# A change to a kernel

A Trainium2 kernel in Tile. Each change is traced through the code before it is run; then its result is given, and at the end why.

## The inputs

From the reference program:

~~~python
D_MODEL = 1024
BATCH = 1
SEQ = 1024
DEPTH = 1
DEC_BATCH = 8
DEC_SEQ = 8
PAST_LEN = 4096
PAGE_SIZE = 128
HEAD_DIM = 64
ATTN_W = D_MODEL // 2
CONV_W = D_MODEL // 4
POOL_W = D_MODEL - ATTN_W - CONV_W
MIX_W = ATTN_W + CONV_W + POOL_W
N_Q_HEADS = ATTN_W // HEAD_DIM
N_KV_HEADS = 2
Q_PER_KV = N_Q_HEADS // N_KV_HEADS
KV_W = N_KV_HEADS * HEAD_DIM
N_BRANCH = 3
CONV_HEADS = CONV_W // HEAD_DIM
CONV_K = 3
CONV_BUF = CONV_K - 1
POOL_WINDOWS = (2, 4, 8, 16)
POOL_GROUPS = len(POOL_WINDOWS)
POOL_GW = POOL_W // POOL_GROUPS
POOL_BUF = max(POOL_WINDOWS) - 1
CMP_BLOCK = 32
CMP_STRIDE = 16
SLC_BLOCK = 64
N_SLC = 16
WINDOW = 512
SLC_QBLOCK = 64
WIN_QBLOCK = 128
FFN_HIDDEN = -(-(8 * D_MODEL) // (3 * 256)) * 256
IN_WIDTHS = (ATTN_W,) + (KV_W,) * 6 + (N_Q_HEADS * N_BRANCH,) + (CONV_W,) * 3 + (POOL_W,)
IN_W = sum(IN_WIDTHS)
IN_SPLITS = tuple(np.cumsum(IN_WIDTHS)[:-1].tolist())
EPS = 1e-6
NEG = -1e30
FORCE = 1e4
ATTN_SCALE = HEAD_DIM ** -0.5
~~~

The reference program's inputs, by name, type and shape:

~~~text
x_prompt: float32 [1, 1024, 1024]
x_sample: float32 [8, 8, 1024]
cache_nsa_kv: float32 [1, 320, 128, 4, 2, 64]
state_win_kv: float32 [1, 8, 512, 2, 2, 64]
state_conv: float32 [1, 8, 2, 256]
state_pool: float32 [1, 8, 15, 256]
page_table: int32 [8, 32]
c_prompt: float32 [1, 1024]
c_sample: float32 [8, 1024]
norm_mix: float32 [1, 1024]
norm_ffn: float32 [1, 1024]
w_ada: float32 [1, 1024, 6144]
b_ada: float32 [1, 6144]
w_in: float32 [1, 1024, 2328]
w_out: float32 [1, 1024, 1024]
q_norm: float32 [1, 64]
k_norm: float32 [1, 3, 64]
cmp_pe: float32 [1, 2, 32, 64]
cmp_w1: float32 [1, 2, 2048, 64]
cmp_w2: float32 [1, 2, 64, 64]
conv_w: float32 [1, 3, 256]
conv_bias: float32 [1, 256]
pool_w: float32 [1, 4, 64, 64]
pool_scale: float32 [1, 256]
w_up: float32 [1, 1024, 5632]
w_down: float32 [1, 2816, 1024]
~~~

## The kernel

This version passes the check below. Parts that the changes do not touch are left out, as marked.

~~~python
from contextlib import ExitStack
import concourse.bass as bass
import concourse.tile as tile
from concourse import mybir
from concourse._compat import with_exitstack
F32 = mybir.dt.float32
F32R = mybir.dt.float32r
BF16 = mybir.dt.bfloat16
I32 = mybir.dt.int32
AF = mybir.ActivationFunctionType
OP = mybir.AluOpType
AX = mybir.AxisListType
PSUM = bass.MemoryType.PSUM
DRAM = bass.MemoryType.DRAM
P = 128
D = 1024
KT = D // P
SEQ = 1024
NB = 8
NT = 8
NS = NB * NT
T = SEQ + NS
# ... lines 23 to 36 left out
NEG = -1e30
FORCE = 1e4
MARGIN = 1.2
AHEAD = 2000
# ... lines 41 to 47 stand in the diff
ORDER = ["q0", "q1", "q2", "q3", "ks", "kw", "kc", "vc", "cg0", "ch0", "bg0", "cg1", "ch1", "bg1", "p0", "p1"]
OUT_SHAPES = {
    "yT": (P, KT, T),
    "kcvcT": (P, 2, T),
# ... lines 52 to 59 left out
class Kernel:
    def __init__(self, ctx, tc, ins, outs):
# ... lines 62 to 64 left out
        self.table = None
        self.tasks = []
    def use(self, eng, cost, ready=0.0, table=None):
        if table is not None and table != self.table:
            self.table = table
            cost += 1.3
        self.t[eng] = max(self.t[eng], ready) + cost
        return self.t[eng]
    def spawn(self, prio, gen):
        self.tasks.append([prio if callable(prio) else lambda: prio, 0.0, gen])
    def run(self, *tasks):
        for prio, gen in tasks:
# ... lines 77 to 83 stand in the diff
            try:
                task[1] = next(task[2]) or 0.0
            except StopIteration:
                self.tasks.remove(task)
    def hold(self, test):
        n = 0
        while not test():
            n += 1
            assert n < 100000
            yield self.t["pe"] + 0.25
# ... lines 94 to 138 left out
    def combine(self, out, a, b, op, n, ready=0.0, eng=None):
        cost = {"dve": 0.06 + n * 0.00107, "pool": 0.06 + n * 0.0023}
        if eng is None:
            eng = min(cost, key=lambda e: max(self.t[e], ready) + cost[e])
# ... lines 143 to 157 left out
    def pool(self, name, side="right", **kw):
        return self.tc.tile_pool(name=name, bufs=1, side=side, reuse_waits="tile", **kw)
    def constants(self):
        nc, i = self.nc, self.i
        c = self.ctx.enter_context(self.pool("const", "left"))
        self.c = c
        self.dram = self.ctx.enter_context(self.tc.tile_pool(name="dram", bufs=1, space=DRAM))
# ... lines 165 to 168 left out
        self.pt = c.tile([1, NB * PAGES], I32, name="pt")
# ... lines 170 to 186 left out
        self.w2 = load("w2", [P, 64])
# ... lines 188 to 202 left out
    def pool_counts(self):
        nc, c = self.nc, self.c
        with self.pool("ctmp") as tp:
            pc = tp.tile([P, 16], F32, name="pc")
            nc.gpsimd.iota(pc, pattern=[[1, 16]], base=1, channel_multiplier=0, allow_small_or_imprecise_dtypes=True)
            pm = tp.tile([P, 2, 16], F32, name="pm")
# ... lines 209 to 212 left out
    def masks(self, c):
        nc = self.nc
        with self.pool("ctmp") as tp:
            z = tp.tile([P, P], F32, name="z")
            nc.gpsimd.memset(z, 0.0)
            def mask(out, n, pattern, base, cm, op):
                m = tp.tile([P, P], F32, name="m", bufs=3)
# ... lines 220 to 222 left out
            self.m_slc = c.tile([P, SEQ], BF16, name="m_slc")
            nc.gpsimd.memset(self.m_slc, 0.0)
            mask(self.m_slc[:, SEQ - P:], P, [[-1, P]], 0, 1, OP.is_ge)
# ... lines 226 to 228 left out
            nc.vector.tensor_copy(self.m_edge[:, 4 * P:], self.m_slc[:, SEQ - P:])
            self.m_cmp = c.tile([P, 63], BF16, name="m_cmp")
            nc.gpsimd.memset(self.m_cmp, 0.0)
            mask(self.m_cmp[:, 55:], 8, [[-16, 8]], -15, 1, OP.is_ge)
            self.rowok = c.tile([P, 1], F32, name="rowok")
# ... lines 234 to 266 stand in the diff
        w = tp.tile([P, 8], F32, name="w")
        nc.gpsimd.iota(w, pattern=[[1, 8]], base=0, channel_multiplier=0, allow_small_or_imprecise_dtypes=True)
        self.m_win = c.tile([P, 512], BF16, name="m_win")
# ... lines 270 to 276 stand in the diff
        nc.vector.tensor_scalar(self.sel.rearrange("a p r -> a (p r)"), si.rearrange("a p b g t -> a (p b g t)"),
                                0.0, None, op0=OP.is_equal)
        hi = tp.tile([P, 8], F32, name="hi")
        for b2 in range(2):
            nc.gpsimd.iota(hi[64 * b2:64 * b2 + 64], pattern=[[-8, 8]], base=0, channel_multiplier=1,
                           allow_small_or_imprecise_dtypes=True)
        hg = tp.tile([P, 8], F32, name="hg")
# ... lines 284 to 286 left out
    def square_sum(self, pool, ss, x, k, n, ready, width=384, eng="dve"):
# ... lines 288 to 290 left out
        r = self.use("act", 0.09 + n * 0.00084, ready, table="silu")
# ... lines 292 to 294 left out
    def ordered(self, eng, f):
        with self.tc.issue_after(self.order[eng].ins) if eng in self.order else ExitStack():
            self.order[eng] = f()
        return self.order[eng]
    def front(self, h, np_, ap, tp):
# ... lines 300 to 304 left out
        X = lambda dst, src: self.ordered("sp", lambda: nc.sync.dma_start(dst, src))
        w = [tp.tile([P, KT, 280], F32R, name="wt_" + z) for z in ("hi", "lo")]
# ... lines 307 to 309 left out
        A(self.sc, ct, AF.Silu)
        x = [tp.tile([P, KT, 384], F32, name="x0"),
# ... lines 312 to 316 left out
        work = lambda: np_.tile([P, 384], F32, name="n_t", bufs=2)
        size = [384, 384, SEQ - CHUNKS[2][0]]
# ... lines 319 to 348 left out
        def square(c, k):
            n = CHUNKS[c][1]
            t = ss if k == 0 else work()[:, :n]
# ... lines 352 to 361 left out
        def sums(c):
# ... lines 363 to 365 left out
            A(rt[c], m[:, 0:3], AF.Sqrt, bias=self.eps[:, 0:1])
# ... lines 367 to 381 left out
        def hi2(c, k):
            A(h[c][0][:, k, :size[c]], x[c][:, k, :size[c]], AF.Identity, bias=sh[:, k, 0:1])
# ... lines 384 to 393 left out
        def out(j, acc):
            r = rt[j // 3][:, j % 3:j % 3 + 1]
            A(self.vt[:, j, 0:256], acc[:, 0:256], AF.Copy, scale=r)
            A(self.gates[:, j, :], acc[:, 256:280], AF.Copy, scale=r)
# ... lines 398 to 426 left out
        for k in range(KT):
            A(w[0][:, k], raw[k // 4][:, k % 4], AF.Copy, scale=s[:, k, 0:1])
# ... lines 429 to 465 left out
        v = x[2][:, :, SEQ - CHUNKS[2][0]:]
# ... lines 467 to 491 left out
        part = work()[:, 0:280]
# ... lines 493 to 496 left out
        A(self.vt[64:128, 8, 0:256], acc[64:128, 0:256], AF.Copy)
# ... lines 498 to 507 left out
        for d, a, n in ((self.vt, 0, 256), (self.gates, 256, 24)):
            V("scalar_tensor_tensor", d[:, 0:8], m[:, None, a:a + n].to_broadcast([P, 8, n]), float(D // 32), d[:, 0:8],
              op0=OP.mult, op1=OP.add)
        nc.gpsimd.dma_start(self.o["vtok"][0:8].rearrange("j p f -> p j f"), self.vt[:, 0:8])
        nc.gpsimd.dma_start(self.o["vtok"][8, 64:128], self.vt[64:128, 8])
        A(self.gates, self.gates, AF.Sigmoid)
        self.table = "sigmoid"
    def compress_setup(self, pool):
# ... lines 516 to 530 left out
        self.give("b", self.use("dve", 0.1, self.t["pe"]))
        self.pec = self.c.tile([P, 1], F32, name="pec")
        pv = pool.tile([P, 1], F32, name="pe_v")
        nc.vector.tensor_copy(pv[0:64], pa[64:128, 1:2])
# ... lines 535 to 540 stand in the diff
    def gather(self, dst, name, b, p0, n, share=0):
        nc = self.nc
        E = mybir.EngineType
        for eng, et, a, m in ((nc.sync, E.SP, 0, n - share), (nc.gpsimd, E.Pool, n - share, share)):
            if m:
                _, regs = nc.values_load_multi_w_load_instructions(
                    self.pt[0:1, b * PAGES + p0 + a:b * PAGES + p0 + a + m], engines=[et], min_val=0,
                    max_val=NPOOL - 1, skip_runtime_bounds_check_because="page tables hold page numbers of the pool")
# ... lines 549 to 556 left out
    def compress(self, pool, batches, ahead):
        nc = self.nc
        last = batches[-1] * 4 + 3 + ahead
        yield from self.hold(lambda: self.tok_last)
        if not self.compressing:
            self.compressing = True
            yield from self.hold(lambda: self.w_load)
            yield from self.compress_setup(pool)
        for b in batches:
            yield from self.hold(lambda: self.post_free)
            self.post_free = False
            vt = self.pair256(0)
            pre = self.pair256(1)
            nc.vector.memset(pre[:, :, 255:256], 0.0)
            for half in range(2):
                uv = (yield from self.bank_of("S")).rearrange("p (v n) -> p v n", v=2)
                for q in range(2):
# ... lines 574 to 578 left out
                    with self.tc.issue_after(self.tok_last.ins) if i < 2 else ExitStack():
# ... lines 580 to 587 left out
                r = self.compress_evac(uv, vt, pre, half)
            self.spawn(0, self.compress_post(pool, b, vt, pre, r))
# ... lines 590 to 592 left out
    def compress_evac(self, uv, vt, pre, half, n=16):
# ... lines 594 to 596 left out
        vg = vt.rearrange("p g (n c) -> p g n c", c=8)[:, :, dst]
        nc.scalar.activation(vg[0:64], src[64:128, 0], AF.Copy)
        nc.scalar.activation(vg[64:128], src[0:64, 1], AF.Copy)
        pg = pre.rearrange("p g (n c) -> p g n c", c=8)[:, :, dst]
# ... lines 601 to 605 left out
    def compress_prompt(self, pool):
        nc = self.nc
        yield from self.hold(lambda: self.cmp_done == EARLY)
        raw = self.stream_tile()
        dst = raw.rearrange("p n (v k g c) -> p v g n k c", v=2, k=KT, g=2)
        src = self.kcv[:, :, 0:SEQ].rearrange("p v (n c k q) -> p v q n k c", n=8, c=8, k=KT)
# ... lines 612 to 617 left out
        yield from self.hold(lambda: self.post_free)
        self.post_free = False
        vt = self.pair256(0)
        pre = self.pair256(1)
        uv = (yield from self.bank_of("S")).rearrange("p (v n) -> p v n", v=2)
        rv = raw.rearrange("p n (v k c) -> p v k n c", v=2, k=KT)
        for kv in range(2):
            for k in range(KT):
                self.mm(uv[:, kv, 0:P], self.w1[:, kv * KT + k, :], rv[:, kv, k], k == 0, k == KT - 1)
        r = self.compress_evac(uv[:, :, 0:P], vt, pre, 0, 8)
# ... lines 628 to 637 stand in the diff
        o = []
        for t in self.cmp_tags:
            o.append((yield from self.bank_of(t)))
        for kv in range(2):
            s = slice(64 * kv, 64 * kv + 64)
            for g in range(2):
                self.mm(o[kv][64 * g:64 * g + 64, 0:w], self.w2[s, :], vt[s, g, 0:w], True, True)
# ... lines 645 to 658 left out
        if b is None:
            self.tr(m[0:w, 256:256 + P], vc)
            nc.vector.tensor_copy(self.vcp, m[0:w, 256:256 + P])
            key, f = self.kcp, lambda a: a
        else:
# ... lines 664 to 667 left out
            key, f = kv[:, :, 0:P], lambda a: a.rearrange("p (h c) -> p h c", h=2)
        self.use("dve", 0.35, self.t["pe"])
        nc.scalar.activation(sq, m[:, 0:w], AF.Sqrt, bias=self.eps[:, 0:1])
        r = self.use("act", 0.4, self.t["pe"], table="sqrt")
        self.give(self.cmp_tags[0], r)
        nc.vector.reciprocal(sq, sq)
        nc.vector.scalar_tensor_tensor(key, f(ko), self.kgain[:, 0:1], f(sq), op0=OP.mult, op1=OP.mult)
# ... lines 675 to 680 left out
    def weights(self, pool, srcs, bufs=2, raw_bufs=2, lo_eng="dve"):
# ... lines 682 to 719 left out
    def head_norm(self, pool, out, acc, n, gain, tag="b", done=None):
        nc = self.nc
        with self.tc.high_priority(offset=AHEAD):
# ... lines 723 to 726 left out
        with self.tc.high_priority(offset=AHEAD):
            self.last_mean = self.mm(m[:, :n], self.mean_h, sq[:, :n], True, True)
            self.last_sqrt = nc.scalar.activation(sq[:, :n], m[:, :n], AF.Sqrt, bias=self.eps[:, 0:1])
            r = self.use("act", 0.09 + n * 0.00084, self.t["pe"], table="sqrt")
# ... lines 731 to 737 left out
    def conv_steps(self, pool, j):
        nc = self.nc
        u = pool.tile([P, 2 + SEQ], F32, name="u")
# ... lines 741 to 751 left out
        def ch_(ch, acc):
            c0, n = CHUNKS[ch]
            np_ = min(n, SEQ - c0)
# ... lines 755 to 765 left out
            if ch == 2:
                nc.gpsimd.dma_start(self.o["convP"][:, j], u[:, SEQ:SEQ + 2])
# ... lines 768 to 774 left out
    def pooling_steps(self, pool, j):
# ... lines 776 to 781 left out
        L = 15 + SEQ
        E = L + NB * 23
        e = pool.tile([P, E], F32, name="pe_x")
# ... lines 785 to 787 left out
        def step(ch, acc):
            c0, n = CHUNKS[ch]
            np_ = min(n, SEQ - c0)
# ... lines 791 to 794 left out
            if ch == 2:
                self.spawn(0, finish(r))
        def finish(r):
            nc.gpsimd.dma_start(self.o["poolP"][:, j], e[:, SEQ:SEQ + 15])
            nc.gpsimd.dma_start(self.o["poolS"][:, j], es[:, :, 8:23])
            s = pool.tile([P, E], F32, name="pe_s")
            s2 = pool.tile([P, E], F32, name="pe_s2")
            def double(dst, src, sh, rows):
                nc.vector.tensor_tensor(dst[rows, sh:], src[rows, sh:], src[rows, :E - sh], op=OP.add)
# ... lines 804 to 823 left out
            for c0, n in CHUNKS:
                m = self.bank()
                np_ = min(n, SEQ - c0)
# ... lines 827 to 829 left out
                y = pool.tile([P, 384], F32, name="py")
                nc.scalar.activation(y[:, :n], m[:, :n], AF.Copy, scale=self.poolsc[:, j:j + 1])
# ... lines 832 to 835 left out
    def input_projection(self, h):
        nc = self.nc
        zp_ = self.pool("zout", "left")
        zp = zp_.__enter__()
        self.vt = zp.tile([P, 9, 256], F32, name="vt_")
# ... lines 841 to 843 left out
        norm_, ada_, tok_ = self.pool("norm"), self.pool("ada"), self.pool("tok", "left")
# ... lines 845 to 851 left out
        zq_ = self.pool("zq", "left")
# ... lines 853 to 855 left out
        self.ada2 = self.pool("ada2", "left")
        self.ada_pool = self.ada2.__enter__()
        with self.pool("z", "left") as z:
            load, split, get = self.weights(z, [self.i["win"][ORDER.index(n)] for n in order], raw_bufs=2, bufs=2)
            def tiles(names, step):
                for nm in names:
                    w = get()
                    load()
                    for ch, (c0, n) in enumerate(CHUNKS):
                        yield max(w[2], max(self.h_at[ch]))
                        if nm in PINNED:
                            heads = self.heads
                            acc = self.project(w, h, ch, n, None, range(KT // 2))
                            yield from self.hold(lambda: self.heads > heads)
# ... lines 870 to 879 left out
            def qk(nm, ch, acc, c0, n):
# ... lines 881 to 886 left out
                self.spawn(0, self.head_norm(hn, out, acc, n, gain, done=done))
# ... lines 888 to 901 left out
            self.spawn(0.6, self.up_weights_ahead())
            self.spawn(0.5, self.late_ada())
# ... lines 904 to 906 left out
            self.spawn(lambda: 0.9 if self.octets <= PACE * (self.z_steps - z0) else 1.5, self.compress_more())
# ... lines 908 to 913 left out
            with self.pool("pooling") as pl:
                self.pooled = 0
                for j, names in ((0, ["ks"]), (1, ["kw"])):
# ... lines 917 to 919 left out
                    yield from self.hold(lambda: self.pooled > j)
            yield from self.hold(lambda: self.formed == AHEAD_W)
            yield from tiles(["q0", "q1", "q2", "q3"], qk)
            yield from self.hold(lambda: self.prompt_at and self.heads == 18 and 5 in self.ada_at)
            hn_.__exit__(None, None, None)
        self.ada2.__exit__(None, None, None)
    def up_weights_ahead(self):
# ... lines 927 to 930 left out
        slot = 0
        for j in range(AHEAD_W):
            yield from self.hold(lambda: self.z_steps >= UNIT_STEPS[j])
# ... lines 934 to 1000 left out
    def key_stacks(self):
        nc = self.nc
        for j in range(2):
            kh, kl = self.K[j]
            for a, n, src in ((64, SEQ, self.ksw[:, j, 0:SEQ]), (0, 64, self.kcp)):
                self.stacks_at = self.split(kh[:, a:a + n], kl[:, a:a + n], src, n, eng="pool" if j else "dve")
                yield max(self.t["dve"], self.t["act"]) - 1.0
    def prompt_attention(self, pool):
        units = [(j, half, br) for j in range(8) for half in range(2) for br in ("slc", "win")]
        self.acc = None
        yield self.stacks_at
        for u, (j, half, br) in enumerate(units):
# ... lines 1013 to 1019 stand in the diff
        self.qs = [pool.tile([P, 4, P], F32R, name=x, bufs=2) for x in ("qh", "ql")]
        self.split(*self.qs, self.q[:, :, j * P:(j + 1) * P], 512)
    def scores(self, pool, u, j, half, br):
        nc, qs = self.nc, self.qs
        nc_ = 8 * j + 7
# ... lines 1025 to 1028 left out
        if br == "slc":
            kj, off = 0, (0 if j < 7 else 64)
            seg = [(1, 64 - off, ns)] + ([(0, 0, nc_)] if j < 7 else [])
            lo, hi, mask, m0 = off, 64 + ns, self.m_slc, SEQ - ns - 64
        else:
# ... lines 1034 to 1036 left out
            mask, m0 = (self.m_edge, -64 - w0) if j >= 4 else (self.m_slc, SEQ - ns - 64)
# ... lines 1038 to 1042 left out
            if a == 0:
                parts.append((1, 0, 0, nc_, zc))
            banks.append(([(a, 0, b - a)], parts))
        if br == "win" and j == 7:
# ... lines 1047 to 1053 stand in the diff
            r = 2 * half + hl
            st = pool.tile([P, 2, 2, 4], F32, name="st", bufs=6)
            t = [0.0, 0.0]
            for x, (pieces, parts) in enumerate(banks):
# ... lines 1058 to 1064 left out
                for g in range(2):
                    t[g] = self.t["pe"] + 0.1
                    for (y, col, p0, n, mk) in parts:
                        z = x if y == 0 else 0
                        self.last_evac = nc.vector.tensor_tensor_reduce(out=Pt[:, 2 * g + hl, col:col + n], in0=S[g][:, p0:p0 + n], in1=mk,
                                                       scale=-1.0, scalar=3e38, op0=OP.add, op1=OP.min,
# ... lines 1071 to 1076 left out
            for y, (b, col, n) in enumerate(seg):
                sy = st[:, :, y]
                for g in range(2):
                    Ps = Pt[:, 2 * g + hl, col:col + n]
                    nc.scalar.activation(Ps, Ps, AF.Exp, scale=-1.0, bias=sy[:, g, 0:1], accum_out=sy[:, g, 1:2])
                    ta = self.use("act", 0.14 + n * 0.00042, t[g] + 0.1, table="exp")
# ... lines 1083 to 1088 left out
                for g in range(2):
                    Ps = Pt[:, 2 * g + hl, col:col + n]
# ... lines 1091 to 1096 left out
        self.spawn(0, self.values(pool, u, j, half, br, Pt, seg, ready + 1.2))
    def values(self, pool, u, j, half, br, Pt, seg, ready):
        nc = self.nc
        w0 = max(0, j - 4)
        tiles = []
        for (b, col, n) in seg:
            if b == 0:
                tiles.append((col, n, [self.vcp[0:n, 64 * g:64 * g + 64] for g in range(2)]))
            else:
                for t in range(n // P):
                    kt = t + (w0 if b == 2 else 0)
                    vo = 0 if b == 1 else P
                    tiles.append((col + t * P, P, [self.vt[:, kt, vo + 64 * g:vo + 64 * g + 64] for g in range(2)]))
        yield ready
        yield from self.hold(lambda: self.v_done == u)
        if br == "slc":
# ... lines 1113 to 1116 left out
        def pv():
            pt, _, some = q.pop(0)
            self.together([lambda x=x, n=n, v=v, col=col, g=g: self.mm(
                A[64 * g:64 * g + 64, 0:256], v[g], pt[:n, x, 2 * g:2 * g + 2],
                br == "slc" and col == tiles[0][0], br == "win" and col == last)
                for x, (col, n, v) in enumerate(some) for g in range(2)])
        full = [v for v in tiles if v[1] == P]
        for some in [full[x:x + 2] for x in range(0, len(full), 2)] + [[v] for v in tiles if v[1] < P]:
            pt = pool.tile([P, 2, 4, P], F32, name="pt", bufs=2)
            k, n = len(some), some[0][1]
            if n < P:
                tr = yield from self.bank_of("S")
                self.together([lambda h=h: self.tr(tr[:n, h * P:(h + 1) * P], Pt[:, h, some[0][0]:some[0][0] + n])
# ... lines 1130 to 1132 left out
            else:
# ... lines 1134 to 1136 left out
                self.together([lambda x=x, h=h, z=z: self.tr(
                    tr[z][:, 256 * x + 64 * h:256 * x + 64 * h + 64],
                    Pt[64 * z:64 * z + 64, h, some[x][0]:some[x][0] + P], self.ident[64 * z:64 * z + 64, 64 * z:64 * z + 64])
# ... lines 1140 to 1152 left out
        if br == "win":
# ... lines 1154 to 1157 left out
        self.v_done = u + 1
    def sample_setup(self, pool):
# ... lines 1160 to 1162 left out
        for g in range(2):
            s = slice(64 * g, 64 * g + 64)
            nc.vector.tensor_copy(
                self.qb[s].rearrange("p b (g r t) -> p g b r t", g=2, r=4)[:, g],
                self.q[s, :, SEQ:].rearrange("p r (b t) -> p b r t", t=NT))
        self.kn = pool.tile([P, 2, 64], F32, name="kn")
        nc.vector.tensor_copy(self.kn, self.ksw[:, :, SEQ:])
# ... lines 1170 to 1172 left out
    def sample_select(self, pool, p, st):
# ... lines 1174 to 1179 left out
        yield from self.hold(lambda: self.cmp_done >= 2 * p + 2 and self.selected == p)
        for b2 in range(2):
            t = pool.tile([P, 2, 256], F32, name="kvc", bufs=2)
# ... lines 1183 to 1193 left out
        pc = pool.tile([P, 257], F32, name="pc")
        nc.vector.memset(pc[:, 0:1], 0.0)
        nc.vector.memset(pc[:, 256:257], 0.0)
        nc.scalar.activation(pc[:, 1:256], S[:, 0:NCMP], AF.Exp, bias=m0[:, 0:1], accum_out=m0[:, 1:2])
        sn = pool.tile([P, 2, 64], F32, name="sn", bufs=2)
        for j, x in enumerate((8, 10)):
            nc.vector.tensor_tensor_reduce(out=sn[:, j], in0=S2[:, 64 * j:64 * j + 64], in1=self.m_new[:, p],
                                           scale=-1.0, scalar=3e38, op0=OP.add, op1=OP.min, accum_out=nm[:, x:x + 1])
        for j, x in enumerate((8, 10)):
            nc.scalar.activation(sn[:, j], sn[:, j], AF.Exp, scale=-1.0, bias=nm[:, x:x + 1], accum_out=den[:, x:x + 1])
# ... lines 1204 to 1210 left out
        self.give("S", self.use("act", 1.0, self.t["pe"], table="exp"))
# ... lines 1212 to 1217 left out
        sc = pool.tile([P, 65], F32, name="scr", bufs=2)
# ... lines 1219 to 1228 left out
        bias = pool.tile([P, 65], F32, name="bias", bufs=2)
        nc.vector.tensor_scalar(bias, sc, 0.0, NEG, op0=OP.is_ge, op1=OP.mult)
        st["bias"] = bias
# ... lines 1232 to 1256 left out
        for j in range(2):
            for b2 in range(2):
                r = self.rows(b2)
                self.mm(o[r, j * P:(j + 1) * P], ct[64:128, 2 + j, r], self.vt[64:128, 8, j * P:(j + 1) * P], True, True)
# ... lines 1261 to 1263 left out
    def sample_load(self, pool):
# ... lines 1265 to 1267 left out
        while self.unit_next < 36:
            fit = [x for x in self.unit_free if self.unit_next < LATE_UNITS or x == "unit"]
# ... lines 1270 to 1273 left out
            t = self.stream_tile() if src == "stream" else pool.tile([P, 8, 256], F32, name="unit", bufs=2)
# ... lines 1275 to 1286 left out
    def sample_attention(self, pool):
        nc = self.nc
        self.loads = {}
        self.unit_free = ["unit"] * 2
        self.stream_left = True
        self.unit_next = 0
        self.sample_load(pool)
        sts = [{} for _ in range(4)]
        self.spawn(1, self.sample_select(pool, 0, sts[0]))
        for u in range(36):
            p, x = divmod(u, 9)
            st = sts[p]
            if x == 0 and p < 3:
                if p > 0:
                    yield from self.hold(lambda: self.combined >= p)
                self.spawn(1, self.sample_select(pool, p + 1, sts[p + 1]))
            yield from self.hold(lambda: "at" in st and u in self.loads and self.u_done >= u - 1)
            kv, at, src = self.loads.pop(u)
            yield max(at, st["at"])
            S = yield from self.bank_of("S")
            for b2 in range(2):
                self.mm(S[self.rows(b2), 0:512], self.qb[:, 2 * p + b2], kv[:, b2, :, 0:P], True, True)
            e = pool.tile([P, 512], F32, name="e", bufs=2)
            nx = x if x < 8 else 9
            v = lambda a: a.rearrange("p (j k) -> p j k", k=64)
            if x < 8:
                i1 = st["bias"][:, 8 * x:8 * x + 8][:, :, None].to_broadcast([P, 8, 64])
                nc.vector.tensor_tensor_reduce(out=v(e), in0=v(S[:, 0:512]), in1=i1, scale=-1.0, scalar=3e38,
                                               op0=OP.add, op1=OP.min, accum_out=st["nm"][:, nx:nx + 1])
            else:
                nc.vector.tensor_tensor_reduce(out=e, in0=S[:, 0:512], in1=self.m_win, scale=-1.0, scalar=3e38,
                                               op0=OP.add, op1=OP.min, accum_out=st["nm"][:, nx:nx + 1])
            t = self.use("dve", 0.63, self.t["pe"] + 0.1)
            self.give("S", t)
            nc.scalar.activation(e, e, AF.Exp, scale=-1.0, bias=st["nm"][:, nx:nx + 1],
                                 accum_out=st["den"][:, nx:nx + 1])
            t = self.use("act", 0.36, t + 0.1, table="exp")
            self.spawn(2, self.sample_values(pool, u, st, kv, e, nx, t + 0.2, src))
            yield 0.0
    def sample_values(self, pool, u, st, kv, e, nx, ready, src):
# ... lines 1327 to 1342 left out
        self.u_done += 1
        if u % 9 == 8:
            yield from self.hold(lambda: self.u_done >= u + 1)
# ... lines 1346 to 1348 left out
    def sample_combine(self, pool, st, p, br):
# ... lines 1350 to 1354 left out
        n = len(br)
        x0 = 1 if br[0][0] else 0
        for x, (a, b) in enumerate(br):
            nc.vector.tensor_reduce(ds_[:, x:x + 1], nm[:, a:b], axis=AX.X, op=OP.min)
        for x, (a, b) in enumerate(br):
            nc.scalar.activation(w[:, a:b], nm[:, a:b], AF.Exp, scale=-1.0, bias=ds_[:, x:x + 1])
        lo, hi = br[0][0], br[-1][1]
        nc.vector.tensor_tensor(dd[:, lo:hi], w[:, lo:hi], den[:, lo:hi], op=OP.mult)
        for x, (a, b) in enumerate(br):
# ... lines 1364 to 1366 left out
        for x, (a, b) in enumerate(br):
# ... lines 1368 to 1380 left out
    def sample_store(self, p, tr, o, mo):
# ... lines 1382 to 1386 left out
                mo[s].rearrange("p r b t -> p b r t"),
                tr[s, 0:P].rearrange("p (b g r t) -> p g b r t", b=2, g=2, r=4)[:, g])
        self.use("dve", 0.4, self.t["pe"])
        (nc.sync if p < 3 else nc.gpsimd).dma_start(self.mix_d[:, 0:4, SEQ + 16 * p:SEQ + 16 * p + 16],
# ... lines 1391 to 1396 stand in the diff
        with self.tc.issue_after(self.last_scale.ins):
# ... lines 1398 to 1416 stand in the diff
        self.mix0 = []
        for k in range(0, KT, 2):
            t = self.pair()
            self.nc.sync.dma_start(t, self.mix_d[:, k:k + 2, 0:HALF])
            self.mix0.append((0, k, t, self.use("dma", 0.8, self.t["pe"]) + 2.2))
    def residual(self, out, acc, m, c0, n, gate, x, pool):
        nc = self.nc
        np_ = min(n, SEQ - c0)
# ... lines 1425 to 1434 left out
        return self.base.tile([P, 2, HALF], F32, name=f"pair{x}")
# ... lines 1436 to 1451 left out
    def output_projection(self, wp, pool, nt, x1, opened):
# ... lines 1453 to 1463 left out
        def split():
            if raw:
                t, at = raw.pop(0)
                with self.tc.issue_after(self.mix_hi.ins) if self.mix_hi else ExitStack():
                    ws.append([self.piece(wp, self.halves(t[:, x * 512:x * 512 + 512]), at, None) for x in range(2)])
        order = [(c, k) for c in range(1, 4) for k in range(0, KT, 2)]
        def fetch():
            if order:
                c, k = order.pop(0)
                t = self.pair()
                with self.tc.issue_after(self.last_hi.ins) if c > 1 else ExitStack():
                    (nc.scalar if c > 1 else nc.gpsimd).dma_start(t, self.mix_d[:, k:k + 2, c * HALF:c * HALF + HALF])
                mx.append((c, k, t, self.use("dma", 0.8, self.t["pe"]) + 2.2))
        def mix(n=1):
            for _ in range(n):
                c, k0, t, at = mx.pop(0)
                with self.tc.issue_after(self.w_hi.ins) if c else ExitStack():
# ... lines 1481 to 1499 left out
        def x_load(n):
            for c, k in xq[:n]:
                dst, src = x1["load"](c, k)
                with self.tc.issue_after(self.last_hi.ins) if c else ExitStack():
# ... lines 1504 to 1506 left out
        for cs in groups:
            ss = {c: nt.tile([P, HALF], F32, name="n_ss", bufs=2) for c in cs}
            for m in range(KT):
                w = ws.pop(0)
                load()
                for c in cs:
# ... lines 1513 to 1531 left out
                    if m == KT - 1:
                        self.spawn(0, self.late_norm(nt, c, x1, ss[c], r + 1.0))
# ... lines 1534 to 1537 left out
    def late_norm(self, nt, ch, x1, ss, ready):
        nc = self.nc
        c0, n = QUARTERS[ch]
        np_ = min(n, SEQ - c0)
        yield ready
        yield from self.hold(lambda: ch < 2 or self.products >= 3 * (ch - 2) + 1)
# ... lines 1544 to 1546 left out
        nc.scalar.activation(rs, m[:, :n], AF.Sqrt, bias=self.eps[:, 0:1])
        r = self.use("act", 0.4, self.t["pe"], table="sqrt")
# ... lines 1549 to 1552 left out
        for x in range(KT):
# ... lines 1554 to 1562 left out
            nc.scalar.activation(t[:, :np_], t[:, :np_], AF.Identity, scale=s[:, k, 0:1], bias=sh[:, k, 0:1])
# ... lines 1564 to 1575 left out
        at = [self.h2_at[2 * p + c, i + 4 * h] for h in range(2) for c in range(2)]
# ... lines 1577 to 1617 left out
    def up(self, fp, j, p, W, H, step):
# ... lines 1619 to 1622 left out
        for y, x in enumerate(PRODUCTS):
            key = {4: "b", 5: "c", 2: "b", 1: "a", 3: "c", 7: "a", 6: "c"}[x]
            first = key not in bank
            yield max(W[y][2], self.op_at[p] if y == 0 else 0.0)
            if first:
                bank[key] = self.bank()
            acc = bank[key][:, :HALF]
# ... lines 1630 to 1648 left out
            elif x == 3:
                s1 = g[:, 1]
                nc.scalar.activation(s1, acc, AF.Silu)
                self.use("act", 0.45, r, table="silu")
# ... lines 1653 to 1753 left out
    def down_gate(self, out, acc, m, c):
        nc = self.nc
        n = min(HALF, SEQ - c * HALF)
# ... lines 1757 to 1760 left out
    def down_plan(self):
# ... lines 1762 to 1776 left out
        def form(x, e):
# ... lines 1778 to 1785 left out
            for z in range(q):
# ... lines 1787 to 1796 left out
                if x == 7:
                    self.nc.scalar.activation(hi, w, AF.Copy, scale=-1.0)
# ... lines 1799 to 1854 left out
        for at, c, h in ((1, 0, 0), (6, 2, 0), (38, 1, 0), (40, 3, 0), (58, 1, 1), (60, 3, 1), (82, 0, 1), (84, 2, 1)):
            add(at, lambda c, h: self.x1_back(c, h), c, h)
        jobs.sort(key=lambda v: v[0])
        self.d_jobs = jobs
    def x1_back(self, c, h):
        n = min(HALF, SEQ - c * HALF)
# ... lines 1861 to 1865 left out
    def down_run(self, dp):
# ... lines 1867 to 1873 left out
        n3 = SEQ - 3 * HALF
# ... lines 1875 to 1891 left out
        for f, (x, p) in enumerate(self.d_phases):
            key = "xyyyyzz"[(2, 1, 6, 7, 4, 5, 3).index(x)], p
            new = x in (2, 1, 5)
            if new:
                bank[key] = [self.bank() for _ in range(4)]
            last = f == len(self.d_phases) - 1
            def product(i, k):
                w, g = self.d_w[x, k], self.d_g[f, k]
                c = slice(P * i, P * i + P)
                self.mm3(bank[key][i][:, :HALF], (w[0][:, c], w[1][:, c]), g, new and k == 0, k == 10, not new)
# ... lines 1902 to 1908 left out
            for k in range(11):
# ... lines 1910 to 1913 left out
                if f == 1 and k == 5:
                    nc.gpsimd.memset(x2[3][:, :, n3:], 0.0)
                    nc.scalar.dma_start(xs, self.x1_d[:, :, SEQ:])
# ... lines 1917 to 1919 left out
    def tail(self):
# ... lines 1921 to 1926 left out
        wt_ = self.pool("wts", "left")
# ... lines 1928 to 1946 left out
        def first_pair():
            yield from self.hold(lambda: self.n2_done >= 2)
# ... lines 1949 to 1952 left out
        self.spawn(0.5, first_pair())
        with self.pool("out", "left") as op:
            yield from self.output_projection(wp, op, nt, x1, None)
        f_ = self.pool("ffn", "left")
        fp = f_.__enter__()
        p1_ = []
        def second_pair():
            yield from self.hold(lambda: self.n2_done >= 4 and state["p0"])
            for i in range(4):
                p1_.append(self.pool(f"p1{i}", "left"))
# ... lines 1963 to 1966 left out
            p1_.append(self.pool("gs", "left"))
            self.gs = p1_[-1].__enter__()
            state["p1"] = True
        self.spawn(0.5, second_pair())
        self.down_plan()
        opened = []
        def close():
            p0_.__exit__(None, None, None)
            opened.append(self.pool("down_g"))
            self.dg = opened[0].__enter__()
# ... lines 1977 to 1988 left out
        with self.pool("down", "left") as dp:
            yield from self.down_run(dp)
        opened[0].__exit__(None, None, None)
        wt_.__exit__(None, None, None)
# ... lines 1993 to 2003 stand in the diff
        self.raw = {}
        self.octets = self.z_steps = 0
        self.cmp_done = self.heads = self.v_done = self.u_done = 0
        self.w_load = None
        self.tok_last = None
        self.constants()
        self.base = self.ctx.enter_context(self.pool("base", "left"))
# ... lines 2011 to 2013 left out
        st_ = self.pool("stream", "left")
        self.stream = st_.__enter__()
        cp_ = self.pool("cmp", "left")
# ... lines 2017 to 2033 left out
        early = lambda: 0.9 if self.octets * 30 < EARLY * 4 * self.z_steps else 2
        self.run((1, self.input_projection(h)), (early, self.compress(cp, range(EARLY), 1)))
        hp_.__exit__(None, None, None)
        self.psum_phase("ps_s", {"S": 6, "a": 2})
# ... lines 2038 to 2049 stand in the diff
        self.g_r = self.dram.tile([P, 2, 7, 2, HALF], F32, name="g_r")
        self.hidden = {}
        self.gs = None
        self.forming = []
# ... lines 2054 to 2058 left out
def decoder_step(ctx: ExitStack, tc: tile.TileContext, ins, outs):
    Kernel(ctx, tc, ins, outs).build()
def layout(inp):
# ... lines 2062 to 2079 left out
    tiles = [np.concatenate([hq[r], hq[4 + r]], 1) for r in range(4)]
# ... lines 2081 to 2106 left out
    d["w2"] = c(f["cmp_w2"][0].reshape(P, 64))
# ... lines 2108 to 2126 left out
def unlayout(r):
# ... lines 2128 to 2132 left out
    vt = np.concatenate([r["vtok"][:8].reshape(SEQ, 256), r["vtok"][8, 64:]], 0)
    kv = np.stack([kcvc[:, 0], kcvc[:, 1], kskw[:, 0], vt[:, :P]], 1).reshape(T, 4, 2, 64)
    win = np.stack([kskw[:, 1], vt[:, P:]], 1).reshape(T, 2, 2, 64)
# ... lines 2136 to 2138 left out
    ws = np.concatenate([old, win[SEQ:].reshape(NB, NT, 2, 2, 64)], 1)
    conv_s = r["convS"].transpose(2, 3, 1, 0).reshape(NB, 2, 256)
    pool_s = r["poolS"].transpose(2, 3, 1, 0).reshape(NB, 15, 256)
    return (
        c(y[:SEQ][None]),
        c(y[SEQ:].reshape(NB, NT, D)),
        c(kv[:SEQ][None, None]),
        c(kv[SEQ:].reshape(NB, NT, 4, 2, 64)[None]),
        c(win[SEQ - 512:SEQ][None, None]),
# ... lines 2148 to 2169 left out
~~~

## The check

Each version is built for the chip and then run in the instruction-level simulator with its race detector on. The run must end, and the outputs must be finite and agree with the reference within bounds. A version can fail by a data race, a semaphore race, a deadlock, NaN or inf, wrong values, a read of memory that it has not written, or a refusal by the build. The simulator fills memory that was never written with NaN and refuses most reads of bytes that still belong to an earlier tile. Tile gives a tile its slot at its first write; tiles of one tag take their slots in the order in which the code first writes them, while other ready work may be reordered; a deadlock over slots is found when the kernel is built.

## Change 1, to the kernel above

~~~diff
--- before.py
+++ after.py
@@ -41,7 +41,7 @@
 EARLY = 3
 PACE = 0.5
 UNIT_STEPS = (1, 12, 21)
-LATE_UNITS = 33
+LATE_UNITS = 34
 PINNED = ("q3",)
 BRANCHES = ((0, 9), (9, 11))
 EPS = 1e-6
@@ -77,7 +77,7 @@
             self.spawn(prio, gen)
         while self.tasks:
             now = self.t["pe"]
-            task = min((x for x in self.tasks if x[1] + MARGIN <= now), key=lambda x: x[0](), default=None)
+            task = min((x for x in self.tasks if x[1] + self.margin <= now), key=lambda x: x[0](), default=None)
             if task is None:
                 task = min(self.tasks, key=lambda x: x[1])
                 self.t["pe"] = max(now, task[1])
@@ -234,33 +234,34 @@
             nc.gpsimd.memset(self.rowok, 1.0)
             nc.gpsimd.affine_select(out=self.rowok, in_=self.rowok, compare_op=OP.is_ge, fill=0.0, base=-31,
                                     pattern=[[0, 1]], channel_multiplier=1)
-    def constants3(self, c):
+    def constants3(self, c, work):
         nc = self.nc
         tp = c
+        wide = lambda n, dt=F32: work.tile([P, 512], F32, name="e", bufs=2)[:, 0:n].bitcast(dt)
         ti = tp.tile([P, 1], I32, name="ti")
         nc.gpsimd.iota(ti, pattern=[[0, 1]], base=0, channel_multiplier=1)
         t7 = tp.tile([P, 1], I32, name="t7")
         nc.vector.tensor_scalar(t7, ti, 7, None, op0=OP.bitwise_and)
         tv = tp.tile([P, 1], F32, name="tv")
         nc.vector.tensor_copy(tv, t7)
-        di = tp.tile([P, P], I32, name="di")
+        di = wide(P, I32)
         nc.gpsimd.iota(di, pattern=[[1, P]], base=P, channel_multiplier=-1)
-        d7 = tp.tile([P, P], I32, name="d7")
+        d7 = wide(P, I32)
         nc.vector.tensor_scalar(d7, di, 7, None, op0=OP.bitwise_and)
-        eq = tp.tile([P, P], F32, name="eq")
+        eq = wide(P)
         nc.vector.tensor_scalar(eq, d7, 0.0, None, op0=OP.is_equal)
         self.rsum = c.tile([P, P], F32, name="rsum")
         nc.gpsimd.memset(self.rsum, 0.0)
         for q in range(4):
             s = slice(32 * q, 32 * q + 32)
             nc.vector.tensor_copy(self.rsum[s, s], eq[s, s])
-        a = tp.tile([P, 4, 64], F32, name="a")
+        a = wide(256).rearrange("p (j k) -> p j k", k=64)
         for b2 in range(2):
             nc.gpsimd.iota(a[64 * b2:64 * b2 + 64], pattern=[[-16, 4], [1, 64]], base=-8 * b2,
                            channel_multiplier=0, allow_small_or_imprecise_dtypes=True)
-        ge = tp.tile([P, 4, 64], F32, name="ge")
+        ge = wide(256).rearrange("p (j k) -> p j k", k=64)
         nc.vector.tensor_scalar(ge, a, 0.0, None, op0=OP.is_ge)
-        ok = tp.tile([P, 4, 64], F32, name="ok")
+        ok = wide(256).rearrange("p (j k) -> p j k", k=64)
         nc.vector.scalar_tensor_tensor(ok, a, tv[:, 0:1], ge, op0=OP.is_le, op1=OP.mult)
         self.m_new = c.tile([P, 4, 64], F32, name="m_new")
         nc.vector.tensor_scalar(self.m_new, ok, -1.0, 1e30, op0=OP.add, op1=OP.mult)
@@ -270,7 +271,7 @@
         nc.gpsimd.memset(self.m_win, 0.0)
         nc.vector.tensor_scalar(self.m_win[:, 0:8], w, tv[:, 0:1], NEG, op0=OP.is_le, op1=OP.mult)
         self.sel = c.tile([P, 4, P], F32, name="sel")
-        si = tp.tile([P, 4, 2, 8, 8], F32, name="si")
+        si = wide(512).rearrange("p (a b g t) -> p a b g t", a=4, b=2, g=8)
         for p in range(4):
             nc.gpsimd.iota(si[:, p], pattern=[[-8, 2], [0, 8], [-1, 8]], base=-64 - 16 * p,
                            channel_multiplier=1, allow_small_or_imprecise_dtypes=True)
@@ -535,6 +536,7 @@
         nc.vector.tensor_copy(pv[64:128], pa[0:64, 3:4])
         nc.vector.tensor_tensor(self.pec[0:64], pa[0:64, 0:1], pv[0:64], op=OP.add)
         nc.vector.tensor_tensor(self.pec[64:128], pa[64:128, 2:3], pv[64:128], op=OP.add)
+        nc.vector.tensor_scalar(self.w2, self.w2, 0.5, None, op0=OP.mult)
         self.cmp_d = self.dram.tile([NB, P, 2, 256], F32, name="cmp_d")
     def stream_tile(self):
         return self.stream.tile([P, 8, 256], F32, name="stream", bufs=3)
@@ -628,10 +630,12 @@
         self.spawn(0, self.compress_post(pool, None, vt, pre, r, 64))
     def compress_post(self, pool, b, vt, pre, r, w=256):
         nc = self.nc
-        nc.vector.tensor_tensor(pre[:, :, 0:w - 1], pre[:, :, 0:w - 1], vt[:, :, 1:w], op=OP.add)
+        nc.vector.scalar_tensor_tensor(pre[:, :, 0:w - 1], pre[:, :, 0:w - 1], self.pec[:, 0:1], vt[:, :, 1:w], op0=OP.add, op1=OP.add)
         r = self.use("dve", 0.1 + w * 0.0023, r)
-        nc.scalar.activation(vt[:, :, 0:w], pre[:, :, 0:w], AF.Silu, bias=self.pec[:, 0:1])
-        r = self.use("act", 0.2 + w * 0.002, r, table="silu") + 0.2
+        nc.scalar.activation(vt[:, :, 0:w], pre[:, :, 0:w], AF.Tanh, scale=0.5)
+        r = self.use("act", 0.2 + w * 0.002, r, table="exp") + 0.1
+        nc.vector.scalar_tensor_tensor(vt[:, :, 0:w], vt[:, :, 0:w], 1.0, pre[:, :, 0:w], op0=OP.add, op1=OP.mult)
+        r = self.use("dve", 0.1 + w * 0.0023, r) + 0.1
         if b is None:
             nc.vector.memset(vt[:, :, w - 1:w], 0.0)
         yield r
@@ -1013,7 +1017,7 @@
             if half == 0 and br == "slc":
                 if j:
                     self.query_parts(self.query_pool, j)
-            yield from self.hold(lambda: self.v_done >= u - 1)
+            yield from self.hold(lambda: self.v_done >= u - 2)
             yield from self.scores(pool, u, j, half, br)
     def query_parts(self, pool, j):
         self.query_pool = pool
@@ -1047,7 +1051,7 @@
             n = cut[-1] - cut[-2]
             banks[-1][0].append((0, n, 64))
             banks[-1][1].append((1, nw, n, nc_, zc))
-        Pt = pool.tile([P, 4, SEQ], F32, name="P", bufs=2)
+        Pt = pool.tile([P, 4, SEQ], F32, name="P", bufs=2) if br == "slc" else pool.tile([P, 4, 704], F32, name="Pw")
         ready = 0.0
         K = self.K[kj]
         for hl in range(2):
@@ -1391,6 +1395,7 @@
                                                     mo.rearrange("p r b t -> p r (b t)"))
     def attention(self, ap, kp_, opened):
         yield from self.key_stacks()
+        self.margin = 2.4
         self.query_parts(ap, 0)
         self.masks(ap)
         self.use("dve", 1.0)
@@ -1398,19 +1403,20 @@
             self.sample_setup(ap)
         kp_.__exit__(None, None, None)
         pp = opened.enter_context(self.pool("prompt"))
-        self.spawn(lambda: 1.8 + 1.0 * self.v_done / 32, self.prompt_attention(pp))
+        self.spawn(lambda: 1.75 + 1.0 * self.v_done / 32, self.prompt_attention(pp))
         yield from self.hold(lambda: self.scored)
+        yield from self.hold(lambda: self.sp)
         with self.tc.issue_after(self.first_evac.ins):
-            self.constants3(ap)
+            self.constants3(ap, self.sp)
         self.use("dve", 3.2)
         self.constants_done = True
     def sample(self, opened, cp, batches):
         share = lambda: 1.9 + 0.4 * (self.cmp_done - EARLY) / (NB - EARLY)
         self.spawn(share, self.compress(cp, batches, 0))
-        sp = opened.enter_context(self.pool("samp", "left"))
+        self.sp = sp = opened.enter_context(self.pool("samp", "left"))
         yield from self.hold(lambda: self.constants_done)
         yield self.t["dve"]
-        self.spawn(lambda: 2.0 + 1.1 * self.u_done / 36, self.sample_attention(sp))
+        self.spawn(lambda: 2.1 + 1.1 * self.u_done / 36, self.sample_attention(sp))
         self.spawn(1.95, self.first_mix())
     def first_mix(self):
         yield from self.hold(lambda: self.cmp_done == NB and self.v_done >= 14)
@@ -1993,11 +1999,13 @@
     def build(self):
         nc = self.nc
         self.ada_at = {}
+        self.margin = MARGIN
         self.h_at = [[0.0] * KT for _ in CHUNKS]
         self.s_free = [0.0, 0.0]
         self.stacks_at = self.prompt_at = None
         self.combined = 0
         self.scored = self.constants_done = False
+        self.sp = None
         self.n2_done = 0
         self.psum_phase("ps_a", {"S": 2, "b": 6})
         self.cmp_tags = ("b", "b")
@@ -2038,12 +2046,14 @@
         self.cmp_tags = ("S", "a")
         with self.pool("att", "left") as ap:
             self.K = [[ap.tile([P, 64 + SEQ], F32R, name=f"k{x}{j}") for x in "hl"] for j in range(2)]
-            with ExitStack() as opened:
+            E = mybir.EngineType
+            with ExitStack() as opened, self.tc.manual_schedule(engines={E.PE}):
                 self.run((0, self.attention(ap, kp_, opened)), (3, self.sample(opened, cp, range(EARLY, NB))))
         for p in self.zout:
             p.__exit__(None, None, None)
         cp_.__exit__(None, None, None)
         st_.__exit__(None, None, None)
+        self.margin = MARGIN
         self.psum_phase("ps_f", {"b": 8})
         self.x1_d = self.dram.tile([P, KT, T], F32, name="x1_d")
         self.g_d = self.dram.tile([P, 2, 7, NH // 2, 2, HALF], F32, name="g_d")
~~~

### Trace

1. The hunks, in order.
- `LATE_UNITS` 33 to 34: which source feeds late tiles in `sample_load`.
- `run`: `MARGIN` becomes `self.margin`.
- `constants3`: takes `work`; `di, d7, eq, a, ge, ok, si` move from own tiles in `ap` to `wide`, tag "e", `bufs=2`, [P, 512] F32 in pool `samp`.
- `compress_setup`: halves `w2` in place.
- `compress_post`: Silu with bias becomes add, Tanh, add-multiply on `vt` and `pre`.
- `prompt_attention`: hold `u - 1` becomes `u - 2`.
- `scores`: win units use a new tag "Pw", [P, 4, 704], pool default of one buffer.
- `attention`, `sample`: margin 2.4, priorities, `self.sp` held for and passed on.
- `build`: initial `margin` and `sp`, PE under `manual_schedule`, margin restored.

2. `self.margin` and `self.sp`. Is either read before it is set? `build` sets `self.margin = MARGIN` and `self.sp = None` ahead of the first printed `run`. `attention` holds on `self.sp`, and `sample` assigns it before its own hold on `constants_done`. `attention` yields in its holds, so `sample` can be picked. There is no cycle between the two generators.

3. `LATE_UNITS`. In `fit`, units below 34 may come from any free source and later ones only from "unit". With `while self.unit_next < 36` that leaves units 34 and 35 on the two "unit" buffers, where it was 33 to 35. The remainder of `sample_load` is left out, so nothing stronger follows.

4. The Silu rewrite. Is the value the same? Let z = `pre + pec + vt`, formed by the first `scalar_tensor_tensor`. Tanh gets `scale=0.5`, giving tanh(z/2). The last operation gives (tanh(z/2) + 1) * z, which is twice silu(z). `w2` is multiplied by 0.5, so the product agrees. `compress_setup` runs once, guarded by `compressing`, so the halving is not repeated. Column w - 1: for a batch, w = 256 and column 255 lies outside the first `scalar_tensor_tensor`; `sample_select` takes only `S[:, 0:NCMP]`, 255 columns. For the prompt, w = 64 and column 63 of `vt` is zeroed afterwards. All operands are F32 in SBUF; `vt` as output and input has the same access pattern. Arithmetic closes.

5. `wide` allocations, traced with two slots. Each call makes a new tile under name "e", so all share one tag, the same tag that `sample_attention` uses with `bufs=2`. The code's first writes come in this order:
- `di`: slot 0, by iota.
- `d7`: slot 1, written by the operation that reads `di`.
- `eq`: needs the third slot use. `di`'s last reader is the `d7` operation, already issued earlier, so slot 0 is released. The `eq` operation reads `d7` in slot 1.
- `a`: fourth. `d7`'s last reader is the `eq` operation, so slot 1 is released; `a` is written by two iotas there.
- `ge`: fifth. `eq`'s last readers are the four `rsum` copies, issued earlier, so slot 0 is released. The `ge` operation reads `a` in slot 1.
So up to `ge` the count holds at two live tiles.

6. Now `ok`, the sixth. Its only writer is
`nc.vector.scalar_tensor_tensor(ok, a, tv[:, 0:1], ge, op0=OP.is_le, op1=OP.mult)`.
Is one of the two slots free when it is first written? Slot 1 holds `a`, and this very instruction reads `a` as its first operand. Slot 0 holds `ge`, and this instruction reads `ge` as its second tensor operand. A slot is released only after all accessors of its tile, and for both tiles the last accessor is this instruction. Its output needs a slot at that first write. The instruction therefore waits for a release that waits for the instruction. Reordering other ready work cannot help, since no other instruction frees `a` or `ge`.

7. Could `ok` share `a`'s tile by being in place? No: `wide(256)` calls `work.tile` again, giving a new tile. Could `a` and `ge` be separate because of their views? `[:, 0:n]`, `.bitcast(dt)` and `.rearrange` only view the tile. Before the change `a`, `ge` and `ok` each had their own name in `ap`, so three could be live at once. With `bufs=2` they cannot.

8. `si`, seventh, would take a slot once `ok` or its neighbours were released; its 512 floats fill the tile exactly (4*2*8*8 = 512). It is not reached.

9. "Pw". Width: the largest win unit has five tiles, 640 columns, plus at most 63 compressed columns for j = 7, so 703 fits in 704. Lifetime: for a win unit u the hold lets `scores` start at `v_done >= u - 2`, which means units up to u - 3 have their values traced. Unit u - 2 is the previous win unit, and its Pw may still await its transposes in `values`. For u = 3, v_done = 1 suffices, while unit 1 still owns the single Pw buffer. The DVE write of unit 3 then waits for PE transposes that the code writes later, and PE now follows the written order under `manual_schedule`. The S matmuls of unit 3 stand ahead of those transposes and need S banks that the blocked evacuation would free. Whether a cycle closes depends on the number of banks in use and on which units the task order interleaves. For slc units, "P" with two buffers holds units u - 2 and u, which is enough. This is a second, conditional suspicion of the same kind.

10. Priorities and margins only reorder generators otherwise. The forecast does not rest on how `manual_schedule` treats the PE queue.

11. Weighing. Step 6 is certain on every schedule: three tiles of one tag are live in one instruction, and the tag has two buffers. Step 9 is only possible. The forecast is that slot allocation finds no way to place `ok` and the build reports a deadlock.

Verdict before the run: it deadlocks (chance of passing: 3 in 100).

### Result

The version deadlocked.

~~~text
DeadlockException: Deadlock detected!
Tile kvc_4653 (needed by I-4654, InstDMACopy from kernel.py::1187) is waiting for a slot of tag 'kvc' (without tag= or offset=, a tile's tag is its name) of pool 'samp' (bufs=2); all of that tag's slots are held by kvc_4036, kvc_4038.
Tile pc_4748 (needed by I-4749, InstMemset from kernel.py::1199) is waiting for a slot of tag 'pc' (without tag= or offset=, a tile's tag is its name) of pool 'samp' (bufs=1); all of that tag's slots are held by pc_4272.
Tile scr_7477 (needed by I-7478, InstMemset from kernel.py::1223) is waiting for a slot of tag 'scr' (without tag= or offset=, a tile's tag is its name) of pool 'samp' (bufs=2); all of that tag's slots are held by scr_4430, scr_4945.
Tile e_3803 (needed by I-3804, InstTensorScalarPtr from kernel.py::265) is waiting for a slot of tag 'e' (without tag= or offset=, a tile's tag is its name) of pool 'samp' (bufs=2); all of that tag's slots are held by e_3798, e_3801.
Tile pair1_4801 (needed by I-4802, InstMemset from kernel.py::572) is waiting for a slot of tag 'pair1' (without tag= or offset=, a tile's tag is its name) of pool 'base' (bufs=1); all of that tag's slots are held by pair1_4305.
Tile qh_5609 (needed by I-5611, InstActivation from kernel.py::146) is waiting for a slot of tag 'qh' (without tag= or offset=, a tile's tag is its name) of pool 'att' (bufs=2); all of that tag's slots are held by qh_4189, qh_4734.
Tile stream_4471 (needed by I-4496, InstDMACopy from kernel.py::552) is waiting for a slot of tag 'stream' (without tag= or offset=, a tile's tag is its name) of pool 'stream' (bufs=3); all of that tag's slots are held by stream_4324, stream_4369, stream_450.
If the tiles on a line above must be live at the same time, raise bufs= for their tag or give some of them another tag.
  line 2176, in kernel: with _tile.TileContext(nc, schedule_with_timeline_sim=True) as tc:
~~~

## Why change 1 failed

Another version passed the same check. Against the failing version (the hunks that bear on the fault; 5 others are left out):

~~~diff
--- before.py
+++ after.py
@@ -234,34 +234,33 @@
             nc.gpsimd.memset(self.rowok, 1.0)
             nc.gpsimd.affine_select(out=self.rowok, in_=self.rowok, compare_op=OP.is_ge, fill=0.0, base=-31,
                                     pattern=[[0, 1]], channel_multiplier=1)
-    def constants3(self, c, work):
+    def constants3(self, c):
         nc = self.nc
         tp = c
-        wide = lambda n, dt=F32: work.tile([P, 512], F32, name="e", bufs=2)[:, 0:n].bitcast(dt)
         ti = tp.tile([P, 1], I32, name="ti")
         nc.gpsimd.iota(ti, pattern=[[0, 1]], base=0, channel_multiplier=1)
         t7 = tp.tile([P, 1], I32, name="t7")
         nc.vector.tensor_scalar(t7, ti, 7, None, op0=OP.bitwise_and)
         tv = tp.tile([P, 1], F32, name="tv")
         nc.vector.tensor_copy(tv, t7)
-        di = wide(P, I32)
+        di = tp.tile([P, P], I32, name="di")
         nc.gpsimd.iota(di, pattern=[[1, P]], base=P, channel_multiplier=-1)
-        d7 = wide(P, I32)
+        d7 = tp.tile([P, P], I32, name="d7")
         nc.vector.tensor_scalar(d7, di, 7, None, op0=OP.bitwise_and)
-        eq = wide(P)
+        eq = tp.tile([P, P], F32, name="eq")
         nc.vector.tensor_scalar(eq, d7, 0.0, None, op0=OP.is_equal)
         self.rsum = c.tile([P, P], F32, name="rsum")
         nc.gpsimd.memset(self.rsum, 0.0)
         for q in range(4):
             s = slice(32 * q, 32 * q + 32)
             nc.vector.tensor_copy(self.rsum[s, s], eq[s, s])
-        a = wide(256).rearrange("p (j k) -> p j k", k=64)
+        a = tp.tile([P, 4, 64], F32, name="a")
         for b2 in range(2):
             nc.gpsimd.iota(a[64 * b2:64 * b2 + 64], pattern=[[-16, 4], [1, 64]], base=-8 * b2,
                            channel_multiplier=0, allow_small_or_imprecise_dtypes=True)
-        ge = wide(256).rearrange("p (j k) -> p j k", k=64)
+        ge = tp.tile([P, 4, 64], F32, name="ge")
         nc.vector.tensor_scalar(ge, a, 0.0, None, op0=OP.is_ge)
-        ok = wide(256).rearrange("p (j k) -> p j k", k=64)
+        ok = tp.tile([P, 4, 64], F32, name="ok")
         nc.vector.scalar_tensor_tensor(ok, a, tv[:, 0:1], ge, op0=OP.is_le, op1=OP.mult)
         self.m_new = c.tile([P, 4, 64], F32, name="m_new")
         nc.vector.tensor_scalar(self.m_new, ok, -1.0, 1e30, op0=OP.add, op1=OP.mult)
~~~

The message's earliest waiting tile is `e_3803`, needed by I-3804, an InstTensorScalarPtr. Counted from the changed file, that instruction is `nc.vector.scalar_tensor_tensor(ok, a, tv[:, 0:1], ge, op0=OP.is_le, op1=OP.mult)`. It is the only writer of `ok`.

Each call of `wide` makes a new tile of name "e" with `bufs=2`. `di`, `d7` and `eq` pass through two slots, because each has had its last reader by the time its slot is wanted. Then `a` and `ge` hold both slots, evidently `e_3798` and `e_3801`. The instruction that reads them both is the one that must first write `ok`. A slot is released only after all its tile's accessors, so the instruction waits for its own completion. That rule comes from Tile and the code; the message confirms the slots.

The other lines (`kvc`, `pc`, `scr`, `pair1`, `qh`, `stream`) have later ids and likely follow, since `m_new`, which needs `ok`, and the later sample work cannot proceed.

The repair gives `a`, `ge` and `ok` their own names in `tp` again, as `ok = tp.tile([P, 4, 64], F32, name="ok")` does, so all three are live together. This cures the cause.

On a chip. The build stops while the instructions are being ordered, so no program exists and nothing reaches a chip.

The trace in hindsight. Step 6 decided it: three tiles of a two-slot tag meet in one instruction, and the message names that wait. Step 9's doubt about `Pw` stays open: no `Pw` wait is in the message, and the passing version returns to `name="P", bufs=2` and `u - 1`, so that fault is not in it; it is not run alone. Steps 2, 3, 4 and 10 gain support, since `self.margin`, `LATE_UNITS`, the Tanh form and `manual_schedule` stand in the version that passed; `self.sp`, from step 2, does not. Step 3 rested partly on left-out lines of `sample_load`. What is said here of the passing version beyond `constants3` rests on the hunks that are left out above.

To carry over. When separate temporaries are merged into one tag, count for each instruction the tiles of that tag it reads and first writes; if that exceeds `bufs`, the instruction waits on itself.
